# A change to a kernel

A Trainium2 kernel in raw Bass. Each change is traced through the code before it is run; then its result is given, and at the end why.

## The inputs

From the reference program:

~~~python
D_MODEL = 1024
BATCH = 1
SEQ = 256
DEPTH = 2
CHUNK = 64
N_META = 16
N_PAD = CHUNK - N_META
N_MIXERS = 2
RMS_EPS = 1e-6
L2_EPS = 1e-6
GDN_QK_HEADS = 8
GDN_V_HEADS = 16
GDN_HEAD_DIM = 128
GDN_CONV = 4
GDN_KEY_DIM = GDN_QK_HEADS * GDN_HEAD_DIM
GDN_VAL_DIM = GDN_V_HEADS * GDN_HEAD_DIM
GDN_QKV_DIM = 2 * GDN_KEY_DIM + GDN_VAL_DIM
GDN_IN = GDN_QKV_DIM + GDN_VAL_DIM + 2 * GDN_V_HEADS
ML_HEADS = 4
ML_QK_DIM = 128
ML_V_DIM = 256
ML_GATE_CAP = 15.0
ML_QK_TOT = ML_HEADS * ML_QK_DIM
ML_V_TOT = ML_HEADS * ML_V_DIM
ML_IN = 2 * ML_QK_TOT + 2 * ML_V_TOT + 2 * ML_HEADS
FFN_DIM = 2816
FFN_CONV = 3
N_GDN_LAYERS = (DEPTH + 1) // 2
N_ML_LAYERS = DEPTH // 2
CONV_WIDTH = 512
CONV_K = 3
SWA_HEADS = 8
SWA_KV_HEADS = 2
SWA_HEAD_DIM = 64
WINDOW = 128
SWA_BLOCK = 128
GLA_HEADS = 4
GLA_DK = 64
GLA_DV = 128
GLA_GATE_RANK = 16
GLA_GATE_TAU = 16.0
GLA_CHUNK = 64
MLA_HEADS = 4
MLA_Q_RANK = 256
MLA_KV_RANK = 128
MLA_NOPE = 64
MLA_ROPE = 32
MLA_V = 128
MLA_BLOCK = 128
def setup_inputs(seed=0):
    out = dict(first_inputs(seed))
    for name, value in second_inputs(seed + 1).items():
        if name != "x":
            out[name + "_2"] = value
    return out
def setup_inputs(seed=0):
    import zlib
    import numpy as np
    out = dict(_drawn_inputs(seed))
    spreads = {}
    factors = {'ev_sinks_2': 8.0,
     'od_gla_w_gate_2': 3.784,
     'od_gla_b_gate_2': 8.0,
     'od_gla_norm_g_2': 8.0,
     'od_mla_q_norm_g_2': 8.0,
     'od_mla_kv_norm_g_2': 8.0}
    for name, (base, spread) in spreads.items():
        noise = np.random.default_rng([zlib.crc32(name.encode()), seed]).standard_normal(out[name].shape)
        drawn = base * np.exp(spread * noise) if base else spread * noise
        out[name] = __import__('jax').numpy.asarray(drawn.astype(out[name].dtype))
    for name, factor in factors.items():
        out[name] = (out[name] * factor).astype(out[name].dtype)
    return out
~~~

## The kernel

This version passes the check below. Parts that the changes do not touch are left out, as marked.

~~~python
from contextlib import ExitStack
import numpy as np
import concourse.bass as bass
from concourse import mybir
from concourse.alu_op_type import AluOpType as ALU
F32 = mybir.dt.float32
F32R = mybir.dt.float32r
ACT = mybir.ActivationFunctionType
AX = mybir.AxisListType.X
P = 128
D = 1024
KC = D // P
N_META, SEQ = 16, 256
T1 = N_META + SEQ
T2 = SEQ
# ... lines 16 to 18 left out
GK, GV, GD = 8, 16, 128
CHUNKS = ((0, T1 % P), (T1 % P, P), (T1 % P + P, P))
NCH, HEAD_T = len(CHUNKS), T1 % P
LEVELS = [1 << s for s in range(1, HEAD_T.bit_length() - 1)]
NF = NCH - 1
GROWS = 48
# ... lines 25 to 36 left out
AHEAD = 3
# ... lines 38 to 44 left out
    def mark(self, name):
        self.seen += 1
        base, turns = self.loop or (0, 1)
        self.table[name] = (base, self.seen, turns)
        return self.sem, 1
    def repeat(self, turns):
        return _Repeat(self, turns)
    def at(self, name, i=None):
        if not self.counted and name not in self.table:
            return self.sem, 1
        base, seen, turns = self.table[name]
        per_turn = self.table.get(("per turn", base), 0)
        if i is None:
            return self.sem, base + (turns - 1) * per_turn + seen
        return self.sem, i * per_turn + (base + seen)
# ... lines 60 to 93 left out
PHASES = [("gdn_in", "tiles", 48), ("gdn_out", "wide", 16), ("up0", "tiles", 44), ("down0", "wide", 22),
# ... lines 95 to 102 left out
COUNT = {n: c for n, _, c in PHASES}
# ... lines 104 to 142 left out
def lay_out(a):
# ... lines 144 to 151 left out
    ev, od = a["ev_w_in_2"][0], a["od_w_in_2"][0]
# ... lines 153 to 219 left out
def build(nc, stream, params, consts, mla, hs_in, out, table):
# ... lines 221 to 238 left out
    rs, rsr = shared("rs", [P, 2, T1], "rsr", [P, 2, T1])
# ... lines 240 to 245 left out
    big, hf = shared("big", [P, 48, T1], "hf", [P, 48, T1])
# ... lines 247 to 249 left out
    bank = [ctx.enter_context(nc.psum_tensor(f"bank{i}", [P, 512], F32)) for i in range(8)]
    def pv(name, k=0, n=1, rows=P):
        lo = AT[name][0] + k
# ... lines 253 to 264 left out
    bank_free = sem("bank_free")
# ... lines 266 to 268 left out
    def S(phase, engine):
        key = f"{phase}_{engine}"
        if key not in steps:
            steps[key] = Steps(sem(key), table, key)
        return steps[key]
# ... lines 274 to 287 left out
    def split_hi(act, n, i=0):
        s = n % SLOTS
        act.wait_ge(block_loaded[s], i * (16 * 8 // SLOTS) + 16 * (n // SLOTS + 1))
        if n >= SLOTS:
            act.wait_ge(block_used, i * 8 + (n - SLOTS + 1))
        nc.scalar.activation(whi[:, s, :], raw[:, s, :], ACT.Copy).then_inc(hi_split, 1)
# ... lines 294 to 299 left out
    def split_all(engine, split, phase, lo=0, count=None):
        b0 = FIRST_BLOCK[phase] + AHEAD + lo
        n = min(count or COUNT[phase] - lo, NBLOCKS - b0)
        if n >= 16:
            with engine.Fori(0, n // 8) as i:
                for j in range(8):
                    split(engine, b0 + j, i)
        for j in range(n // 8 * 8 if n >= 16 else 0, n):
            split(engine, b0 + j)
# ... lines 309 to 313 left out
    def pe_tiles(pe, phase, g0, name, count=None, meanwhile=lambda k: None):
        b0, n = FIRST_BLOCK[phase], count or COUNT[phase]
        T = width(phase)
        mm = nc.tensor.matmul
        for k in range(KC + 1):
            if k < KC:
                w = slice(k * P, (k + 1) * P)
                pe.wait_ge(*S("norm", "act").at(f"{name}_hi{k}"))
                for j in range(AHEAD):
                    o, s = rhs_out(g0 + j, phase), (b0 + j) % SLOTS
                    if k == 0:
                        pe.wait_ge(block_split, b0 + j + 1)
                        pe.wait_ge(bank_free, g0 + j + 1)
                    mm(o, whi[:, s, w], xs[:, k, 0:T], start=(k == 0), stop=False)
                    mm(o, wlo[:, s, w], xs[:, k, 0:T], start=False, stop=False)
            if k:
                meanwhile(k - 1)
                w = slice((k - 1) * P, k * P)
                pe.wait_ge(*S("norm", "dve").at(f"{name}_lo{k - 1}"))
                for j in range(AHEAD):
                    last = mm(rhs_out(g0 + j, phase), whi[:, (b0 + j) % SLOTS, w], xs[:, KC + k - 1, 0:T], start=False, stop=(k == KC))
                    if k == KC:
                        last.then_inc(block_used, 1)
        def tile(j, i=0):
            g = g0 + j
# ... lines 339 to 343 left out
        turns = (n - AHEAD) // 8
        if turns:
            with pe.Fori(0, turns) as i:
                for j in range(AHEAD, AHEAD + 8):
                    tile(j, i)
        for j in range(AHEAD + turns * 8, n):
# ... lines 350 to 353 left out
        return TB if phase in ("up2", "od_in", "up3") else T2
    def rhs_out(g, phase):
        return bank[g % 8][:, 0:width(phase)]
    def wide_done(engine, phase, m):
        if m < 7:
            engine.wait_ge(*S("wide", "pe").at(f"{phase}_m{m}"))
# ... lines 360 to 366 stand in the diff
        def rows(k, i=None):
            at = k if i is None else i * 8 + k
            lo = n + k if i is None else i * 8 + (n + k)
            pe.wait_ge(block_split, (0 if i is None else i * 8) + (b0 + k + 1))
            ready(pe, k, i)
            for m in range(8):
                if k == 0 and i is None:
                    pe.wait_ge(bank_free, g0 + m + 1)
                    bank_ready(pe, (g0 + m) % 8)
# ... lines 376 to 382 stand in the diff
            with pe.Fori(0, 2) as i:
                for k in range(1, 9):
                    rows(k, i)
            for k in range(17, 22):
                rows(k)
        else:
            for k in range(n):
                rows(k)
# ... lines 391 to 396 left out
    def act_scale(act, name, g, dst, T, count, eps):
        act.wait_ge(*S("norm", "pe").at(name))
        nc.scalar.activation(dst, bank[g % 8][:, 0:T], ACT.Ln, bias=eps, scale=1.0 / count).then_inc(bank_free, 1)
        act.wait_ge(bank_free, 8 + g + 1)
        nc.scalar.activation(dst, dst, ACT.Exp, scale=-0.5).then_inc(*S("norm", "act").mark(f"{name}_scale"))
    def pre_pe(pe, name, g):
        pe_sum(pe, name, g, lambda m: sq[:, m, :], T1)
    def pre_act(act, name, g, ready, meanwhile=lambda: None):
        for m in range(KC):
            ready(act, m)
            nc.scalar.activation(sq[:, m, :], hs[:, m, :], ACT.Square).then_inc(*S("norm", "act").mark(f"{name}_{m}"))
        meanwhile()
        act_scale(act, name, g, rs[:, 0, :], T1, D, eps_1)
        pre_act_hi(act, name)
    def pre_dve(dve, name, row):
        dve.wait_ge(*S("norm", "act").at(f"{name}_scale"))
        for m in range(KC):
            nc.vector.scalar_tensor_tensor(y[:, m, :], hs[:, m, :], pv("norm_w", row * KC + m), rs[:, 0, :],
# ... lines 415 to 423 left out
    def mix_act(act, name, src, n, ready):
        ready(act)
        for k in range(n):
            nc.scalar.activation(hf[:, k, 0:src(k).shape[1]], src(k), ACT.Copy).then_inc(*S("norm", "act").mark(f"{name}_hi{k}"))
    def mix_dve(dve, name, src, n, ready):
        ready(dve)
        for k in range(n):
            T = src(k).shape[1]
# ... lines 432 to 438 stand in the diff
                pe.wait_ge(bank_free, g + 1)
            who, mark, ap = src(m)
            pe.wait_ge(*S("norm", who).at(mark))
            last = nc.tensor.matmul(bank[g % 8][:, 0:T], ones, ap, start=first, stop=last_one)
        if last_one:
            last.then_inc(*S("norm", "pe").mark(name))
    def post_src(name):
# ... lines 446 to 464 stand in the diff
            dve.wait_ge(*S("norm", "act").at(f"{name}_{m}"))
            nc.vector.tensor_scalar(y[:, m, :], bank[(g - 8 + m) % 8][:, 0:T1], pv("norm_w", row * KC + m), None, ALU.mult).then_inc(bank_free, 1)
        scaled(0)
        for m in range(1, FIRST_SUM):
            dve.wait_ge(*S("norm", "act").at(f"{name}_{m}"))
# ... lines 470 to 480 stand in the diff
        dve.wait_ge(*v.at(f"{name}_y{m}"))
        nc.vector.tensor_tensor(hs[:, m, :], hs[:, m, :], y[:, m, :], ALU.add).then_inc(*v.mark(f"{name}_h{m}"))
    def pair_sum(dve, name, m, T):
        v = S("norm", "dve")
        dve.wait_ge(*S("norm", "act").at(f"{name}_{m}"))
        nc.vector.tensor_tensor(sq[:, m, 0:T], sq[:, m - 1, 0:T], sq[:, m, 0:T], ALU.add).then_inc(*v.mark(f"{name}_pair{m}"))
    def pairs_in_wave(pe, name, g, T):
        def src(m):
            return "dve", f"{name}_pair{m}", sq[:, m, 0:T]
        def meanwhile(k):
            if k % 2 == 0 and k:
                sums_pe(pe, name, src, g, ((k - 1, k == 2, False),), T)
            if k == KC - 1:
                sums_pe(pe, name, src, g, ((KC - 1, False, True),), T)
        return meanwhile
# ... lines 496 to 509 left out
    def next_act(act, post, name, row, g, phase):
        for m in range(KC):
            act.wait_ge(*S("norm", "dve").at(f"{post}_h{m}"))
            nc.scalar.activation(xs[:, m, :], hs[:, m, :], ACT.Copy, scale=pv("norm_w", row * KC + m)).then_inc(*S("norm", "act").mark(f"{name}_hi{m}"))
            nc.scalar.activation(sq[:, m, :], hs[:, m, :], ACT.Square).then_inc(*S("norm", "act").mark(f"{name}_{m}"))
            if m == 4:
                split_hi(act, fourth(phase))
        act_scale(act, name, g, rs[:, 0, :], T1, D, eps_1)
# ... lines 518 to 574 left out
    w_bias = head_v[:, 0:8]
    def ffn_act(act, f, g0):
        st, v, b0, c0 = S("ffn", "act"), S("ffn", "dve"), FIRST_BLOCK[f"up{f}"], CONV0[f"up{f}"]
        def pair(j, i, base):
# ... lines 579 to 582 left out
            if f < 2:
# ... lines 584 to 587 left out
                act.wait_ge(bank_free, ii * 8 + (8 + g0 + t + 2))
                o = cv[:, 2 * j, :]
                nc.scalar.activation(o, o, ACT.Silu).then_inc(*st.mark(f"silu{f}_{base}_{j}"))
            else:
                for a in range(2):
# ... lines 593 to 595 left out
                    if a == 0:
                        act.wait_ge(*st.at(f"wb{f}_{base}_{j}0", i))
                        nc.scalar.activation(cv[:, 2 * j, 0:T2], tiles[0][0][:, 0:T2], ACT.Silu, bias=wb).then_inc(*st.mark(f"silu{f}_{base}_{j}"))
                        split_hi(act, b0 + t + 1 + TAIL, ii)
        pairs(act, pair, st)
    def ffn_dve(dve, f, g0):
        st, a_, b0 = S("ffn", "dve"), S("ffn", "act"), FIRST_BLOCK[f"up{f}"]
        T = T1 if f < 2 else T2
        dve.wait_ge(*S("norm", "act").at(f"pre{2 * f + 1}_scale" if f < 2 else f"ln{2 * f - 4}v_scale"))
        def pair(j, i, base):
            t, ii = base + 2 * j, 0 if i is None else i
            tiles = ffn_tiles(f, g0, j, i, base)
            def scaled(a):
                dve.wait_ge(block_used, ii * 8 + (b0 + t + a + 1))
                u = tiles[a][0][:, 0:T]
                nc.vector.tensor_tensor(u, u, rs[:, 0, 0:T], ALU.mult).then_inc(*st.mark(f"u{f}_{base}_{j}{a}"))
# ... lines 612 to 623 left out
    def ffn_pool(pool, f, g0):
        st, T = S("ffn", "pool"), T1 if f < 2 else T2
        def pair(j, i, base):
# ... lines 627 to 635 left out
            else:
                pool.wait_ge(bank_free, ii * 8 + (8 + g0 + base + 2 * j + 2))
# ... lines 638 to 641 left out
    def ffn_ready(f):
        def ready(pe, k, i):
            c = 8 + CONV0[f"up{f}"] + 2 * (k + 1)
            pe.wait_ge(conv_taken, c if i is None else i * 16 + c)
        return ready
    G, _g = {}, 0
# ... lines 648 to 652 left out
        G[name] = _g
        _g += n
    def used_after(phase):
        return FIRST_BLOCK[phase] + COUNT[phase]
    at = lambda ap, c: ap[:, CHUNKS[c][0]:CHUNKS[c][0] + CHUNKS[c][1]]
# ... lines 658 to 694 left out
    G_tok, bias, el, eG, gt = (tabs[:, NCH * GROWS + n * NCH * GV:NCH * GROWS + (n + 1) * NCH * GV] for n in range(5))
# ... lines 696 to 705 left out
    def gates_pe(pe, name, g, cols, base, width, T, rhs, ready):
        w = pv(base, 0, KC * width).rearrange("p (k n) -> p k n", k=KC)
        for n, (lo, m) in enumerate(cols):
            pe.wait_ge(bank_free, g + n + 1)
            for k in range(KC):
                if n == 0:
                    pe.wait_ge(*ready(k))
                last = nc.tensor.matmul(bank[(g + n) % 8][0:m, 0:T], w[:, k, lo:lo + m], rhs(k), start=(k == 0), stop=(k == KC - 1))
            last.then_inc(*S("gates", "pe").mark(f"{name}{n}"))
    def gdn_gates_act(act):
# ... lines 716 to 719 left out
        A(row_x, bank[g % 8][0:GROWS, 0:T1], ACT.Identity, bias=rows("gdn_dt"), scale=rows("gdn_sign")).then_inc(bank_free, 1)
        act.wait_ge(bank_free, 8 + g + 1)
        A(row_t, row_x, ACT.Abs).then_inc(*a_.mark("abs"))
        A(rows("gdn_a_log"), rows("gdn_a_log"), ACT.Exp).then_inc(*a_.mark("ea"))
        act.wait_ge(*a_.at("abs"))
        A(row_t, row_t, ACT.Exp, scale=-1.0).then_inc(*a_.mark("e"))
        act.wait_ge(*a_.at("e"))
        A(row_t, row_t, ACT.Ln, bias=1.0).then_inc(*a_.mark("softplus"))
# ... lines 728 to 744 left out
        lo = AT["gdn_conv"][0]
        W = par[:, lo:lo + 128].rearrange("p (t k) -> p t k", k=4)
        return [(bank[(G["gdn_in"] + 2 * j + a) % 8], 2 * j + a, W[:, i * 8 + (2 * j + a), :]) for a in range(2)]
    def gdn_in_dve(dve):
        st_, g0, b0 = S("gin", "dve"), G["gdn_in"], FIRST_BLOCK["gdn_in"]
        dve.wait_ge(bank_free, 8 + g0)
# ... lines 751 to 755 left out
    def gdn_in_act(act):
        st_, g0, b0, c0 = S("gin", "act"), G["gdn_in"], FIRST_BLOCK["gdn_in"], CONV0["gdn_in"]
        with act.Fori(0, 4) as i, st_.repeat(4):
            for j in range(4):
# ... lines 760 to 765 left out
                act.wait_ge(bank_free, i * 8 + (8 + g0 + 2 * j + 2))
# ... lines 767 to 769 left out
    def z_pe(pe, j):
# ... lines 771 to 774 left out
        else:
            pe.wait_ge(*S("gdn", "act").at(f"z{j - 2}"))
# ... lines 777 to 779 left out
    def z_out_act(act, j):
        act.wait_ge(block_used, Z0 + j + 1)
        nc.scalar.activation(big[:, 32 + j, :], bank[3 + j % 2][:, 0:T1], ACT.Copy).then_inc(*S("gdn", "act").mark(f"z{j}"))
    def gdn_pe(pe):
# ... lines 784 to 787 left out
        pe.wait_ge(bank_free, 8 + G["gdn_out"])
# ... lines 789 to 801 left out
        for c, (lo, n) in enumerate(CHUNKS):
# ... lines 803 to 843 left out
        for k in range(GK):
# ... lines 845 to 853 left out
            if k > 1:
                pe.wait_ge(*a_.at(f"D{k - 2}"))
# ... lines 856 to 1073 left out
    def gdn_banks_read(pe, b):
        pe.wait_ge(*S("gdn", "dve").at(f"f{8 + B_OUT.index(b)}"))
    def gdn_act(act):
# ... lines 1077 to 1085 left out
        A(rk_row, bank[7][0:GROWS, 0:T1], ACT.Ln, bias=con_eps[0:GROWS, 0:1]).then_inc(*a_.mark("rk_ln"))
        act.wait_ge(*a_.at("rk_ln"))
        A(rk_row, rk_row, ACT.Exp, scale=-0.5).then_inc(*a_.mark("rk"))
# ... lines 1089 to 1094 left out
        A(eg_row, bank[1][0:GROWS, 0:T1], ACT.Exp).then_inc(*a_.mark("eg"))
        A(eG, bank[6][:, 144:192], ACT.Exp).then_inc(*a_.mark("eG"))
        A(gt, bank[6][:, 192:240], ACT.Exp).then_inc(*a_.mark("gt"))
# ... lines 1098 to 1100 left out
        A(el, el, ACT.Exp).then_inc(*a_.mark("el"))
# ... lines 1102 to 1108 left out
        for k in range(GK):
# ... lines 1110 to 1115 left out
            for a in range(2):
                for c in (1, 2):
                    w = slice(256 * a + (c - 1) * P, 256 * a + c * P)
                    A(decay[k % 2][:, w], bank[EB[k % 2]][:, w], ACT.Exp, bias=col(bias, c, 2 * k + a)
                      ).then_inc(*a_.mark(f"D{k}" if (a, c) == (1, 2) else f"D{k}_{a}{c}"))
# ... lines 1121 to 1125 left out
            if k == 1:
                split(2)
                act.wait_ge(*m.at("cH"))
                for g in range(2):
                    A(el0[:, g:g + 1], bank[2][:, 256 + g:257 + g], ACT.Exp, bias=st[:, 2 + g:3 + g]).then_inc(*a_.mark("el0" if g else "el0a"))
            if k == 2:
                act.wait_ge(*m.at("cE"))
                for g in range(2):
                    A(D0[:, g * P:(g + 1) * P], bank[2][:, 256 + g * P:384 + g * P], ACT.Exp, bias=st[:, 2 + g:3 + g]).then_inc(*a_.mark("cD" if g else "cDa"))
# ... lines 1135 to 1172 left out
        for g in range(2):
            A(vd0[:, g * P:(g + 1) * P], bank[2][:, 256 + g * P:384 + g * P], ACT.Copy, scale=el0[:, g:g + 1]).then_inc(*a_.mark("vd0" if g else "vd0a"))
# ... lines 1175 to 1192 left out
        for f in range(2):
            act.wait_ge(*m.at(f"X32_{f}"))
            A(x32[f][32:64, :, :], pairs_of(bank[6 + f][32:64, :], 32), ACT.Copy, scale=-1.0).then_inc(*a_.mark(f"x32_{f}"))
# ... lines 1196 to 1199 left out
        for f in range(2):
            act.wait_ge(*m.at(f"X64_{f}"))
            A(x64[f][64:128, 0:8, :], pairs_of(bank[(6, 0)[f]][64:128, :], 64), ACT.Copy, scale=-1.0).then_inc(*a_.mark(f"x64_{f}"))
# ... lines 1203 to 1205 left out
        def row_scale(g):
# ... lines 1207 to 1210 left out
            A(o_row, bank[7][0:GROWS, 0:T1], ACT.Ln, scale=1.0 / GD, bias=con_eps[0:GROWS, 1:2]).then_inc(*a_.mark(f"ln{g}"))
            act.wait_ge(*a_.at(f"ln{g}"))
            A(o_row, o_row, ACT.Exp, scale=-0.5).then_inc(*a_.mark(f"or{g}"))
# ... lines 1214 to 1244 left out
    def gdn_hi(act, k):
        act.wait_ge(*S("gdn", "pe").at(f"P{NSTEP - 1}"))
        act.wait_ge(*S("gdn", "dve").at(f"f{k}"))
        nc.scalar.activation(hf[:, k, :], big[:, 32 + k, :], ACT.Copy).then_inc(*S("norm", "act").mark(f"gdn_hi{k}"))
# ... lines 1249 to 1251 left out
    def gdn_dve(dve):
# ... lines 1253 to 1263 left out
        tt(by_c(bias), tok[:, :, GV:2 * GV], by_c(G_tok), ALU.subtract).then_inc(*v.mark("bias"))
        dve.wait_ge(*v.at("bias"))
        tt(el, bank[6][:, 192:240], bias, ALU.add).then_inc(*v.mark("ela"))
# ... lines 1267 to 1286 left out
        for k in range(GK):
            dve.wait_ge(*a_.at(f"D{k}"))
# ... lines 1289 to 1411 left out
    def gdn_scaled(dve, h, b):
        dve.wait_ge(*S("gdn", "pe").at(f"r{h}"))
        dve.wait_ge(*S("gdn", "pool").at(f"x{h}"))
        nc.vector.scalar_tensor_tensor(big[:, 32 + h, :], bank[b][:, 0:T1], pv("gdn_norm"), big[:, 32 + h, :], ALU.mult, ALU.mult
                                       ).then_inc(*S("gdn", "dve").mark(f"f{h}"))
    def gdn_lo(dve, k):
        dve.wait_ge(*S("norm", "act").at(f"gdn_hi{k}"))
        nc.vector.tensor_tensor(hf[:, 16 + k, :], big[:, 32 + k, :], hf[:, k, :].bitcast(F32), ALU.subtract).then_inc(*S("norm", "dve").mark(f"gdn_lo{k}"))
# ... lines 1420 to 1422 left out
    def gdn_pool(pool):
# ... lines 1424 to 1436 left out
        for k in range(GK):
            pool.wait_ge(*a_.at(f"D{k}"))
# ... lines 1439 to 1480 left out
    def ml_gates_act(act, split):
# ... lines 1482 to 1490 left out
        A(f_row, f_row, ACT.Identity, bias=pv("ml_fb", rows=MH)).then_inc(*s.mark("fb"))
        A(i_row, i_row, ACT.Identity, bias=pv("ml_ib", rows=MH)).then_inc(*s.mark("ib"))
        act.wait_ge(*s.at("fb"))
        A(f_row, f_row, ACT.Tanh, scale=1.0 / GATE_CAP).then_inc(*s.mark("tf"))
        act.wait_ge(*s.at("ib"))
        A(i_row, i_row, ACT.Tanh, scale=1.0 / GATE_CAP).then_inc(*s.mark("i"))
# ... lines 1497 to 1500 left out
        A(s_row, s_row, ACT.Exp, scale=-GATE_CAP).then_inc(*s.mark("ef"))
        act.wait_ge(*s.at("ef"))
        A(s_row, s_row, ACT.Ln, bias=1.0).then_inc(*s.mark("lf"))
        split(2)
    def scan(dve, s, tag, src, other, op, T, meanwhile=lambda n: None):
# ... lines 1506 to 1525 left out
    def ml_gates_dve(dve):
# ... lines 1527 to 1530 left out
        tt(i_row, i_row, rs[0:MH, 0, :], ALU.mult).then_inc(*s.mark("row_i"))
        tt(f_row, f_row, rs[0:MH, 0, :], ALU.mult).then_inc(*s.mark("row_f"))
# ... lines 1533 to 1554 left out
    def ml_sigmoid(act, t):
        a_ = S("ml", "act")
        act.wait_ge(*((bank_free, 8 + G["ml_in"] + t + 1) if t < ML_FIRST else S("ml", "dve").at(f"tile{t}")))
# ... lines 1558 to 1570 left out
    def ml_tile_pe(pe, t):
# ... lines 1572 to 1575 left out
        else:
            pe.wait_ge(*S("ml", "dve").at(f"tile{t - 2}"))
# ... lines 1578 to 1584 left out
        for b, (lo, n) in enumerate(JB):
# ... lines 1586 to 1595 left out
        for b, (lo, n) in enumerate(JB):
# ... lines 1597 to 1648 left out
    def ml_banks_read(pe, b):
# ... lines 1650 to 1657 left out
    def ml_act(act):
# ... lines 1659 to 1661 left out
        def weights(h):
# ... lines 1663 to 1665 left out
            A(em[h % 2], ML_B[:, 0:T1], ACT.Exp, scale=-2.0).then_inc(*a_.mark(f"em{h}"))
            act.wait_ge(*v.at(f"Z{h}"))
            A(zbuf[:, 0:416], zbuf[:, 0:416], ACT.Exp, scale=-1.0).then_inc(*a_.mark(f"Ea{h}"))
            A(zbuf[0:16, 416:432], zbuf[0:16, 416:432], ACT.Exp, scale=-1.0).then_inc(*a_.mark(f"E{h}"))
# ... lines 1670 to 1685 left out
        def scale(h):
            act.wait_ge(*v.at(f"t{h}"))
            A(rden, rden, ACT.Ln, scale=1.0 / MV).then_inc(*a_.mark(f"ln{h}"))
            act.wait_ge(*a_.at(f"ln{h}"))
            A(rden, rden, ACT.Exp, scale=-0.5).then_inc(*a_.mark(f"rs{h}"))
        def high(h):
            for k in (2 * h, 2 * h + 1):
                act.wait_ge(*v.at(f"o{k // 2}{k % 2}"))
                A(hf[:, ML_HALF + k, :], mix[:, k, :], ACT.Copy).then_inc(*S("norm", "act").mark(f"ml_hi{k}"))
# ... lines 1695 to 1717 left out
    def ml_dve(dve):
# ... lines 1719 to 1744 left out
        def scaled(h):
            dve.wait_ge(*a_.at(f"rs{h}"))
            for d in range(2):
                stt(mix[:, 2 * h + d, :], (ML_D, ML_E)[d][:, 0:T1], pv("ml_norm", 2 * h + d), rden, ALU.mult, ALU.mult).then_inc(*v.mark(f"w{h}{d}"))
# ... lines 1749 to 1755 left out
        def low(h):
            for k in (2 * h, 2 * h + 1):
                dve.wait_ge(*S("norm", "act").at(f"ml_hi{k}"))
                tt(hf[:, ML_HALF + 8 + k, :], mix[:, k, :], hf[:, ML_HALF + k, :].bitcast(F32), ALU.subtract
# ... lines 1760 to 1769 left out
        for h in range(MH):
# ... lines 1771 to 1777 left out
            scaled(h)
# ... lines 1779 to 1790 left out
    def ml_pool(pool):
        v, pl = S("ml", "dve"), S("ml", "pool")
        for h in range(MH):
            pool.wait_ge(*v.at(f"P{h}"))
            for b, (lo, n) in enumerate(JB):
                o = pbuf[h % 2][0:n, OFF[b]:OFF[b] + n]
# ... lines 1797 to 1816 stand in the diff
        if phase:
            act.wait_ge(block_used, used_after(PHASE_BEFORE[phase]) - 1)
            nc.scalar.activation(xs[:, 0:KC, T2:TB], alone(beta, 2), ACT.Copy).then_inc(*a_.mark(f"{name}_bhi"))
        for m in range(KC):
            act.wait_ge(*S("norm", "dve").at(f"{name}_c{m}"))
            if phase:
                nc.scalar.activation(xs[:, m, 0:T2], yt(m), ACT.Copy, scale=gain[:, m:m + 1]).then_inc(*a_.mark(f"{name}_hi{m}"))
            nc.scalar.activation(sqt(m), yt(m), ACT.Square).then_inc(*a_.mark(f"{name}v_{m}"))
            if phase and m == 4:
                split_hi(act, fourth(phase))
        act.wait_ge(bank_free, 8 + g + 1)
        act_scale(act, name + "v", g + 1, rs[:, 0, 0:T2], T2, D, eps_ln)
    def ln_dve(dve, n, which, layer, phase, wide, split):
        name, g = f"ln{n}", G[f"lm{n}"]
# ... lines 1831 to 1833 left out
        total = rs[:, 1, 0:T2]
        for m in range(KC):
            wide_done(dve, wide, m)
            stt(yt(m), X(m), ALPHA, bank[(g - 8 + m) % 8][:, 0:T2], ALU.mult, ALU.add).then_inc(*st.mark(f"{name}_y{m}"))
            if 1 <= m < YSUM:
# ... lines 1839 to 1842 left out
            if m == 1:
                nc.vector.memset(w_bias[:, 0:1], 0.0).then_inc(bank_free, 1)
        dve.wait_ge(*st.at(f"{name}_y{KC - 1}"))
        nc.vector.memset(w_bias[:, 0:1], 0.0).then_inc(bank_free, 7)
# ... lines 1847 to 1856 left out
        for m in range(KC):
            stt(yt(m), bank[g % 8][:, 0:T2], -1.0 / D, yt(m), ALU.mult, ALU.add).then_inc(*st.mark(f"{name}_c{m}"))
            if m == KC - 1:
                dve.wait_ge(*st.at(f"{name}_c{m}"))
                nc.vector.memset(w_bias[:, 0:1], 0.0).then_inc(bank_free, 1)
# ... lines 1862 to 1870 left out
    def residual_dve(dve, n, which, layer):
        st = S("norm", "dve")
        dve.wait_ge(*S("norm", "act").at(f"ln{n}v_scale"))
        for m in range(KC):
            nc.vector.scalar_tensor_tensor(yt(m), yt(m), pv(which, 2 * layer * KC + m), rs[:, 0, 0:T2], ALU.mult, ALU.mult
                                           ).then_inc(*st.mark(f"ln{n}_g{m}"))
    def residual_act(act, n, which, layer):
        for m in range(KC):
            act.wait_ge(*S("norm", "dve").at(f"ln{n}_g{m}"))
            nc.scalar.activation(X(m), yt(m), ACT.Identity, bias=pv(which, (2 * layer + 1) * KC + m)).then_inc(*S("norm", "act").mark(f"ln{n}_x{m}"))
    PHASE_BEFORE = {"up2": "ev_out", "od_in": "down2", "up3": "od_out"}
    EV_FIRST = 6
    def ev_in_act(act):
        g0, b0 = G["ev_in"], FIRST_BLOCK["ev_in"]
        for t in range(EV_FIRST):
            split_hi(act, b0 + t + TAIL)
            act.wait_ge(block_used, b0 + t + 1)
            nc.scalar.activation(big[:, 12 + t, 0:T2], bank[(g0 + t) % 8][:, 0:T2], ACT.Copy).then_inc(bank_free, 1)
    OD_KINDS = [(ACT.Identity, 0.125)] * 2 + [(ACT.Identity, 1.0)] * 6 + [(ACT.Silu, 1.0)] * 4 + [(ACT.Identity, 1.0)] * 5
    def od_in_act(act):
        g0, b0, a_, v = G["od_in"], FIRST_BLOCK["od_in"], S("od", "act"), S("od", "dve")
        for t, (fn, scale) in enumerate(OD_KINDS):
# ... lines 1893 to 1895 left out
            nc.scalar.activation(wb, bk[:, T2:T2 + 1], ACT.Copy, scale=scale).then_inc(*a_.mark(f"wb{t}"))
            act.wait_ge(*a_.at(f"wb{t}"))
            nc.scalar.activation(big[:, t, 0:T2], bk[:, 0:T2], fn, scale=scale, bias=wb).then_inc(bank_free, 1)
    def od_in_dve(dve):
        g0, b0, v = G["od_in"], FIRST_BLOCK["od_in"], S("od", "dve")
        dve.wait_ge(*S("norm", "act").at("ln1v_scale"))
        for t in range(COUNT["od_in"]):
            u = bank[(g0 + t) % 8][:, 0:T2]
            dve.wait_ge(block_used, b0 + t + 1)
            nc.vector.tensor_tensor(u, u, rs[:, 0, 0:T2], ALU.mult).then_inc(*v.mark(f"u{t}"))
# ... lines 1906 to 1920 left out
    def attn_pe(pe, ph, units, vtok, meanwhile=lambda n: None):
# ... lines 1922 to 1952 left out
    def attn_act(act, ph, U, sink, slot, meanwhile=lambda n: None):
        m, v, a_ = S(ph, "pe"), S(ph, "dve"), S(ph, "act")
        A = nc.scalar.activation
        for n in range(QB):
            W = 128 * (n + 1)
            for us in halves(U):
                act.wait_ge(*v.at(f"e{n}_{us[0]}"))
                if sink:
                    es = st8(2)[:, us[0]:us[-1] + 1]
                    A(es, es, ACT.Exp).then_inc(*a_.mark(f"es{n}_{us[0]}"))
                for u in us:
                    p = probs[:, u * W:(u + 1) * W]
                    A(p, p, ACT.Exp, bias=st8(1)[:, u:u + 1]).then_inc(*a_.mark(f"e{n}_{u}"))
# ... lines 1966 to 1974 left out
    def attn_dve(dve, ph, U, scale, mask, sink, meanwhile=lambda n: None):
# ... lines 1976 to 2016 left out
    def swa_scores(pe, j):
# ... lines 2018 to 2020 left out
        if j == 0:
            pe.wait_ge(bank_free, 8 + G["ev_out"])
# ... lines 2023 to 2052 left out
    def ev_tile_pe(pe, j):
        n = FIRST_BLOCK["ev_in"] + j
        pe.wait_ge(block_split, n + 1)
        if j < EV_FIRST + 2:
            pe.wait_ge(bank_free, 8 + G["ev_out"])
        else:
            pe.wait_ge(*S("ev", "act" if j < 16 and j % 2 == 0 else "dve").at(f"tile{j - 2}"))
# ... lines 2060 to 2062 left out
    def even_banks_read(pe, b):
        if b in (4, 5):
            pe.wait_ge(*S("ev", "dve").at(f"tile{12 + b}"))
    def even_pe(pe):
        ev_tile_pe(pe, 6)
        pe.wait_ge(bank_free, 8 + G["ev_out"])
# ... lines 2069 to 2089 left out
    def even_act(act):
# ... lines 2091 to 2093 left out
        def tile(j):
            split_hi(act, b0 + j + TAIL)
            if j < 14 and j % 2 == 0:
                act.wait_ge(block_used, b0 + j + 1)
                A(cv[:, (j - 6) // 2, 0:T2], bank[4][:, 0:T2], ACT.Copy).then_inc(*S("ev", "act").mark(f"tile{j}"))
        def exps(j):
# ... lines 2100 to 2102 left out
            for i in range(len(us)):
                p = swa_p[j][:, i * W:(i + 1) * W]
                A(p, p, ACT.Exp, bias=swa_s(j, 1)[:, i:i + 1]).then_inc(*a_.mark(f"e{j}_{i}"))
            A(swa_s(j, 2), swa_s(j, 2), ACT.Exp).then_inc(*a_.mark(f"e{j}"))
# ... lines 2107 to 2115 left out
        def high(k):
            A(hf[:, k, 0:T2], mix[:, k, 0:T2], ACT.Copy).then_inc(*S("norm", "act").mark(f"ev_hi{k}"))
# ... lines 2118 to 2139 left out
        for t in range(4):
            tile(14 + t)
            act.wait_ge(*S("ev", "dve").at(f"tile{14 + t}"))
            high(4 + t)
    def even_dve(dve):
# ... lines 2145 to 2148 left out
        def tile(j):
            split_lo(dve, b0 + j + TAIL)
            if j < 14 and j % 2:
                z = cv[:, (j - 7) // 2, 0:T2]
                dve.wait_ge(block_used, b0 + j + 1)
                dve.wait_ge(*S("ev", "act").at(f"tile{j - 1}"))
# ... lines 2155 to 2199 left out
        def low(k):
            dve.wait_ge(*S("norm", "act").at(f"ev_hi{k}"))
            tt(hf[:, 8 + k, 0:T2], mix[:, k, 0:T2], hf[:, k, 0:T2].bitcast(F32), ALU.subtract).then_inc(*S("norm", "dve").mark(f"ev_lo{k}"))
# ... lines 2203 to 2263 left out
    def gla_keys_act(act, parts):
        A, v, a_ = nc.scalar.activation, S("gla", "dve"), S("gla", "act")
        for part in parts:
            if part == 0:
                act.wait_ge(*v.at("dq"))
                A(QG, QG, ACT.Exp).then_inc(*a_.mark("qg"))
            act.wait_ge(*v.at(f"k{part}"))
            if part < PH:
                A(KG[part], KG[part], ACT.Exp, scale=-1.0).then_inc(*a_.mark(f"k{part}"))
            else:
                A(KP[part - PH], KP[part - PH], ACT.Exp, scale=-1.0).then_inc(*a_.mark(f"k{part}a"))
                A(QP[part - PH], QP[part - PH], ACT.Exp).then_inc(*a_.mark(f"k{part}"))
# ... lines 2276 to 2298 left out
    def odd_pe(pe):
        m, v, a_ = S("gla", "pe"), S("gla", "dve"), S("gla", "act")
        mm = nc.tensor.matmul
        pe.wait_ge(bank_free, 8 + G["od_out"])
# ... lines 2303 to 2325 left out
    def odd_act(act):
        m, a_ = S("gla", "pe"), S("gla", "act")
        A = nc.scalar.activation
        act.wait_ge(bank_free, 8 + G["od_out"])
# ... lines 2330 to 2333 left out
        for t in range(2):
            A(LA[:, t, :], bank[0][:, t * T2:(t + 1) * T2], ACT.Identity, bias=pv("gla_b", t)).then_inc(*a_.mark(f"x{t}"))
# ... lines 2336 to 2338 left out
        A(LB, LB, ACT.Exp, scale=-1.0).then_inc(*a_.mark("e"))
        act.wait_ge(*a_.at("e"))
        A(LB, LB, ACT.Ln, bias=1.0).then_inc(*a_.mark("ln"))
# ... lines 2342 to 2349 left out
        for h in range(4):
            act.wait_ge(*m.at(f"ss{h}"))
            A(gs[h], bank[3 + h][:, 0:T2], ACT.Ln, scale=1.0 / 128, bias=eps_1).then_inc(*a_.mark(f"l{h}"))
        for h in range(4):
            act.wait_ge(*a_.at(f"l{h}"))
            A(gs[h], gs[h], ACT.Exp, scale=-0.5).then_inc(*a_.mark(f"r{h}"))
    def odd_dve(dve):
# ... lines 2357 to 2359 left out
        dve.wait_ge(*a_.at("ln"))
# ... lines 2361 to 2387 left out
    def odd_pool(pool):
        a_, pl = S("gla", "act"), S("gla", "pool")
        pool.wait_ge(bank_free, 8 + G["od_out"])
# ... lines 2391 to 2436 left out
    def mla_norm_act(act):
# ... lines 2438 to 2440 left out
        for n, name in enumerate(("q", "kv")):
            A(crs[n], bank[3 + n][:, 0:T2], ACT.Ln, scale=1.0 / (256, 128)[n], bias=eps_1).then_inc(*a_.mark(f"l{name}"))
        for n, name in enumerate(("q", "kv")):
            act.wait_ge(*a_.at(f"l{name}"))
            A(crs[n], crs[n], ACT.Exp, scale=-0.5).then_inc(*a_.mark(f"r{name}"))
# ... lines 2446 to 2488 left out
    eps_1 = con_eps[:, 0:1]
# ... lines 2490 to 2493 left out
    def mix_ready(name):
        return lambda pe, k, i: pe.wait_ge(*S("norm", "dve").at(f"{name}_lo{k}"))
# ... lines 2496 to 2518 left out
    def _(act):
        act.wait_ge(hs_loaded, 16)
        act.wait_ge(*S("init", "pool").at("epsq"))
        nc.scalar.preload_act_table_set(LN_EXP)
        pre_act(act, "pre0", G["pre0"], lambda act, m: None, lambda: [split_hi(act, n) for n in range(AHEAD)])
        act.wait_ge(loaded, 32)
        gdn_gates_act(act)
        nc.scalar.preload_act_table_set(SILU)
        gdn_in_act(act)
# ... lines 2528 to 2552 stand in the diff
        ev_in_act(act)
        nc.scalar.preload_act_table_set(LN_EXP)
        even_act(act)
        split_all(act, split_hi, "ev_out", 1)
        nc.scalar.preload_act_table_set(LN_EXP)
# ... lines 2558 to 2561 left out
        split_all(act, split_hi, "down2", 1)
        nc.scalar.preload_act_table_set(LN_EXP)
        ln_act(act, 1, "ln_ffn", 0, 'od_in')
        act.wait_ge(block_used, used_after("down2"))
# ... lines 2566 to 2571 left out
        mix_act(act, "od", mix2, 8, odd_done)
        split_all(act, split_hi, "od_out", 1)
# ... lines 2574 to 2578 left out
        split_all(act, split_hi, "down3", 1)
# ... lines 2580 to 2583 left out
    def _(dve):
        nc.vector.memset(rs[:, 0, 0:1], 0.0).then_inc(bank_free, 8)
        nc.vector.memset(rs[:, 1, 0:1], 0.0).then_inc(conv_taken, 8)
        dve.wait_ge(loaded, 32)
        for n in range(AHEAD):
# ... lines 2589 to 2598 left out
        split_all(dve, split_lo, "down0", 1, COUNT["down0"] - 2)
        post_dve(dve, "post1", G["post1"], 3, lambda: split_lo(dve, used_after("down0") + AHEAD - 1))
        next_dve(dve, "post1", "pre2", 4, "ml_in")
        ml_gates_dve(dve)
        ml_dve(dve)
        split_all(dve, split_lo, "ml_out", 1, COUNT["ml_out"] - 2)
        post_dve(dve, "post2", G["post2"], 5, lambda: split_lo(dve, used_after("ml_out") + AHEAD - 1))
        next_dve(dve, "post2", "pre3", 6, "up1")
        ffn_dve(dve, 1, G["up1"])
        split_all(dve, split_lo, "down1", 1, COUNT["down1"] - 2)
        post_dve(dve, "post3", G["post3"], 7, lambda: split_lo(dve, used_after("down1") + AHEAD - 1))
        last_dve(dve, "post3", "b2")
        split_all(dve, split_lo, "ev_in", 1, EV_FIRST)
        even_dve(dve)
        split_all(dve, split_lo, "ev_out", 1, COUNT["ev_out"] - 2)
        ln_dve(dve, 0, "ln_mix", 0, 'up2', "ev_out", lambda: split_lo(dve, used_after("ev_out") + AHEAD - 1))
        ffn_dve(dve, 2, G["up2"])
        residual_dve(dve, 0, "ln_mix", 0)
        split_all(dve, split_lo, "down2", 1, COUNT["down2"] - 2)
        ln_dve(dve, 1, "ln_ffn", 0, 'od_in', "down2", lambda: split_lo(dve, used_after("down2") + AHEAD - 1))
        od_in_dve(dve)
        odd_dve(dve)
        mix_dve(dve, "od", mix2, 8, odd_done)
        split_all(dve, split_lo, "od_out", 1, COUNT["od_out"] - 2)
        ln_dve(dve, 2, "ln_mix", 1, 'up3', "od_out", lambda: split_lo(dve, used_after("od_out") + AHEAD - 1))
        ffn_dve(dve, 3, G["up3"])
        residual_dve(dve, 2, "ln_mix", 1)
        split_all(dve, split_lo, "down3", 1)
        ln_dve(dve, 3, "ln_ffn", 1, None, "down3", lambda: split_lo(dve, used_after("down3") + AHEAD - 1))
        residual_dve(dve, 3, "ln_ffn", 1)
    @block.tensor
    def _(pe):
        pe.wait_ge(loaded, 32)
        pre_pe(pe, "pre0", G["pre0"])
        gates_pe(pe, "gdn", G["gdn_g"], ((0, GROWS),), "gdn_gates", GROWS, T1, xk, lambda k: S("norm", "dve").at(f"pre0_x{k}"))
        pe_tiles(pe, "gdn_in", G["gdn_in"], "pre0", 32)
# ... lines 2635 to 2665 stand in the diff
    ctx.close()
INPUTS = ["stream", "params", "consts", "mla", "hs"]
def kernel(**inputs):
    import concourse.bacc as bacc
    from concourse.bass_utils import run_bass_kernel_spmd
    table = {}
# ... lines 2672 to 2679 left out
    return np.ascontiguousarray(result.reshape(P, KC, T2).transpose(2, 1, 0).reshape(1, T2, D))
~~~

## The check

Each version is built for the chip and then run in the instruction-level simulator with its race detector on. The run must end, and the outputs must be finite and agree with the reference within bounds. A version can fail by a data race, a semaphore race, a deadlock, NaN or inf, wrong values, a read of memory that it has not written, or a refusal by the build. The simulator fills memory that was never written with NaN and refuses most reads of bytes that still belong to an earlier tile.

## Change 1, to the kernel above

~~~diff
--- before.py
+++ after.py
@@ -360,7 +360,7 @@
         else:
             engine.wait_ge(block_used, used_after(phase))
     ML_HALF = 24
-    def pe_wide(pe, phase, g0, ready, bank_ready=lambda pe, b: None, meanwhile=lambda m: None):
+    def pe_wide(pe, phase, g0, ready, bank_ready=lambda pe, b: None):
         b0, n = FIRST_BLOCK[phase], COUNT[phase]
         T = T1 if b0 < FIRST_BLOCK["ev_in"] else T2
         up = ML_HALF if phase == "ml_out" else 0
@@ -376,7 +376,6 @@
                 last = three(rhs_out(g0 + m, phase), (b0 + k) % SLOTS, m, hf[:, up + at, 0:T], hf[:, up + lo, 0:T], k == 0, k == n - 1)
                 if i is None and k == n - 1 and m < 7:
                     last.then_inc(*S("wide", "pe").mark(f"{phase}_m{m}"))
-                    meanwhile(m)
             last.then_inc(block_used, 1)
         if n == 22:
             rows(0)
@@ -432,7 +431,11 @@
             dve.wait_ge(*S("norm", "act").at(f"{name}_hi{k}"))
             nc.vector.tensor_tensor(hf[:, n + k, 0:T], src(k), hf[:, k, 0:T].bitcast(F32), ALU.subtract
                                     ).then_inc(*S("norm", "dve").mark(f"{name}_lo{k}"))
-    FIRST_SUM = 5
+    FIRST_SUM = 3
+    def keep_clock(pe, g, n):
+        pe.wait_ge(bank_free, g + 1)
+        for _ in range(n):
+            nc.tensor.matmul(bank[g % 8][:, 0:T2], hf[:, 0, 0:P], hf[:, 1, 0:T2], start=True, stop=True)
     def sums_pe(pe, name, src, g, parts, T):
         for m, first, last_one in parts:
             if first:
@@ -446,19 +449,19 @@
         def src(m):
             return ("dve", f"{name}_sum{FIRST_SUM - 1}", sq[:, 0, :]) if m == 0 else ("act", f"{name}_{m}", sq[:, m, :])
         return src
-    def post_in_row(pe, name, g):
-        def meanwhile(m):
-            if m == 6:
-                sums_pe(pe, name, post_src(name), g, ((0, True, False), (FIRST_SUM, False, False)), T1)
-        return meanwhile
     def post_pe(pe, name, g):
-        sums_pe(pe, name, post_src(name), g, ((6, False, False), (7, False, True)), T1)
+        sums_pe(pe, name, post_src(name), g, ((3, True, False), (4, False, False), (0, False, False), (5, False, False),
+                                              (6, False, False), (7, False, True)), T1)
+        keep_clock(pe, g + 1, 16)
     def post_act(act, name, g, phase):
         for m in range(KC):
             wide_done(act, phase, m)
             nc.scalar.activation(sq[:, m, :], bank[(g - 8 + m) % 8][:, 0:T1], ACT.Square).then_inc(*S("norm", "act").mark(f"{name}_{m}"))
-        act.wait_ge(bank_free, 8 + g)
-        act_scale(act, name, g, rs[:, 1, :], T1, D, eps_1)
+        split_hi(act, used_after(phase) + AHEAD - 1)
+        act.wait_ge(*S("norm", "pe").at(name))
+        nc.scalar.activation(rs[:, 1, :], bank[g % 8][:, 0:T1], ACT.Ln, bias=eps_1, scale=1.0 / D).then_inc(*S("norm", "act").mark(f"{name}_ln"))
+        act.wait_ge(*S("norm", "act").at(f"{name}_ln"))
+        nc.scalar.activation(rs[:, 1, :], rs[:, 1, :], ACT.Exp, scale=-0.5).then_inc(*S("norm", "act").mark(f"{name}_scale"))
     def post_dve(dve, name, g, row, split):
         v = S("norm", "dve")
         def scaled(m):
@@ -470,11 +473,14 @@
             if m > 1:
                 dve.wait_ge(*v.at(f"{name}_sum{m - 1}"))
             nc.vector.tensor_tensor(sq[:, 0, :], sq[:, 0, :], sq[:, m, :], ALU.add).then_inc(*v.mark(f"{name}_sum{m}"))
-        for m in range(1, KC):
+        for m in range(1, AHEAD + 2):
             scaled(m)
         split()
+        for m in range(AHEAD + 2, KC):
+            scaled(m)
         dve.wait_ge(bank_free, 8 + g)
         dve.wait_ge(*S("norm", "act").at(f"{name}_scale"))
+        nc.vector.memset(w_bias[:, 0:1], 0.0).then_inc(bank_free, 1)
     def add_y(dve, name, m):
         v = S("norm", "dve")
         nc.vector.tensor_tensor(y[:, m, :], y[:, m, :], rs[:, 1, :], ALU.mult).then_inc(*v.mark(f"{name}_y{m}"))
@@ -1797,20 +1803,16 @@
                 nc.gpsimd.tensor_tensor(o, o, cn("upto")[0:n, 0:n], ALU.mult).then_inc(*pl.mark(f"P{h}" if b == 2 else f"P{h}{b}"))
     X = lambda k: hs[:, k, N_META:T1]
     yt, sqt = (lambda m: y[:, m, 0:T2]), (lambda m: sq[:, m, 0:T2])
-    YSUM = 4
+    YSUM = 3
     def ln_src(name):
         def src(m):
             return ("dve", f"{name}_ysum{YSUM - 1}", rs[:, 1, 0:T2]) if m == 0 else ("dve", f"{name}_y{m}", yt(m))
         return src
-    def ln_in_row(pe, n):
-        name, g = f"ln{n}", G[f"lm{n}"]
-        def meanwhile(m):
-            if m == 6:
-                sums_pe(pe, name + "m", ln_src(name), g, ((0, True, False), (YSUM, False, False)), T2)
-        return meanwhile
     def ln_pe(pe, n):
         name, g = f"ln{n}", G[f"lm{n}"]
-        sums_pe(pe, name + "m", ln_src(name), g, ((YSUM + 1, False, False), (6, False, False), (7, False, True)), T2)
+        sums_pe(pe, name + "m", ln_src(name), g, ((0, True, False), (3, False, False), (4, False, False), (5, False, False),
+                                                  (6, False, False), (7, False, True)), T2)
+        keep_clock(pe, g + 1, 8)
     def ln_act(act, n, which, layer, phase):
         name, g, a_ = f"ln{n}", G[f"lm{n}"], S("norm", "act")
         gain, beta = (pv(which, (2 * layer + s) * KC, KC) for s in range(2))
@@ -2528,25 +2530,25 @@
         nc.scalar.preload_act_table_set(LN_EXP)
         gdn_act(act)
         gdn_mix_act(act)
-        split_all(act, split_hi, "gdn_out", 0)
+        split_all(act, split_hi, "gdn_out", 0, COUNT["gdn_out"] - 1)
         nc.scalar.preload_act_table_set(LN_EXP)
         post_act(act, "post0", G["post0"], "gdn_out")
         next_act(act, "post0", "pre1", 2, G["pre1"], "up0")
         nc.scalar.preload_act_table_set(SILU)
         ffn_act(act, 0, G["up0"])
-        split_all(act, split_hi, "down0", 1)
+        split_all(act, split_hi, "down0", 1, COUNT["down0"] - 2)
         nc.scalar.preload_act_table_set(LN_EXP)
         post_act(act, "post1", G["post1"], "down0")
         next_act(act, "post1", "pre2", 4, G["pre2"], "ml_in")
         ml_in_act(act)
         ml_act(act)
-        split_all(act, split_hi, "ml_out", 1)
+        split_all(act, split_hi, "ml_out", 1, COUNT["ml_out"] - 2)
         nc.scalar.preload_act_table_set(LN_EXP)
         post_act(act, "post2", G["post2"], "ml_out")
         next_act(act, "post2", "pre3", 6, G["pre3"], "up1")
         nc.scalar.preload_act_table_set(SILU)
         ffn_act(act, 1, G["up1"])
-        split_all(act, split_hi, "down1", 1)
+        split_all(act, split_hi, "down1", 1, COUNT["down1"] - 2)
         nc.scalar.preload_act_table_set(LN_EXP)
         post_act(act, "post3", G["post3"], "down1")
         last_act(act, "post3", "b2")
@@ -2635,31 +2637,31 @@
         gdn_pe(pe)
         in_wave = lambda name: pairs_in_wave(pe, name, G[name], T1)
         ln_wave = lambda n: pairs_in_wave(pe, f"ln{n}v", G[f"lv{n}"], T2)
-        pe_wide(pe, "gdn_out", G["gdn_out"], mix_ready("gdn"), gdn_banks_read, post_in_row(pe, "post0", G["post0"]))
+        pe_wide(pe, "gdn_out", G["gdn_out"], mix_ready("gdn"), gdn_banks_read)
         post_pe(pe, "post0", G["post0"])
         pe_tiles(pe, "up0", G["up0"], "pre1", None, in_wave("pre1"))
-        pe_wide(pe, "down0", G["down0"], ffn_ready(0), meanwhile=post_in_row(pe, "post1", G["post1"]))
+        pe_wide(pe, "down0", G["down0"], ffn_ready(0))
         post_pe(pe, "post1", G["post1"])
         pe_tiles(pe, "ml_in", G["ml_in"], "pre2", ML_FIRST, in_wave("pre2"))
         ml_pe(pe)
-        pe_wide(pe, "ml_out", G["ml_out"], mix_ready("ml"), ml_banks_read, meanwhile=post_in_row(pe, "post2", G["post2"]))
+        pe_wide(pe, "ml_out", G["ml_out"], mix_ready("ml"), ml_banks_read)
         post_pe(pe, "post2", G["post2"])
         pe_tiles(pe, "up1", G["up1"], "pre3", None, in_wave("pre3"))
-        pe_wide(pe, "down1", G["down1"], ffn_ready(1), meanwhile=post_in_row(pe, "post3", G["post3"]))
+        pe_wide(pe, "down1", G["down1"], ffn_ready(1))
         post_pe(pe, "post3", G["post3"])
         pe_tiles(pe, "ev_in", G["ev_in"], "b2", EV_FIRST)
         even_pe(pe)
-        pe_wide(pe, "ev_out", G["ev_out"], mix_ready("ev"), even_banks_read, meanwhile=ln_in_row(pe, 0))
+        pe_wide(pe, "ev_out", G["ev_out"], mix_ready("ev"), even_banks_read)
         ln_pe(pe, 0)
         pe_tiles(pe, "up2", G["up2"], "ln0", None, ln_wave(0))
-        pe_wide(pe, "down2", G["down2"], ffn_ready(2), meanwhile=ln_in_row(pe, 1))
+        pe_wide(pe, "down2", G["down2"], ffn_ready(2))
         ln_pe(pe, 1)
         pe_tiles(pe, "od_in", G["od_in"], "ln1", None, ln_wave(1))
         odd_pe(pe)
-        pe_wide(pe, "od_out", G["od_out"], mix_ready("od"), meanwhile=ln_in_row(pe, 2))
+        pe_wide(pe, "od_out", G["od_out"], mix_ready("od"))
         ln_pe(pe, 2)
         pe_tiles(pe, "up3", G["up3"], "ln2", None, ln_wave(2))
-        pe_wide(pe, "down3", G["down3"], ffn_ready(3), meanwhile=ln_in_row(pe, 3))
+        pe_wide(pe, "down3", G["down3"], ffn_ready(3))
         ln_pe(pe, 3)
         for k in range(KC):
             ln_wave(3)(k)
~~~

### Trace

1. Hunks in order.
 - `pe_wide` loses `meanwhile`.
 - `FIRST_SUM` goes 5 to 3; `keep_clock` is new: it waits on `bank_free`, reads `hf[:, 0]` and `hf[:, 1]`, and writes `bank[g % 8]`.
 - `post_in_row` goes; `post_pe` issues all sums and 16 extra matmuls.
 - `post_act` takes one late `split_hi`, and its Ln marks `{name}_ln` instead of incrementing `bank_free`.
 - `post_dve` splits after `scaled(4)`, and a memset of `w_bias[:, 0:1]` increments `bank_free`.
 - `YSUM` goes 4 to 3; `ln_in_row` goes; `ln_pe` issues all sums and 8 extra matmuls.
 - Four ACT `split_all` counts fall by one; the PE call sites lose `meanwhile`.

2. Does the post sum still cover eight terms once? The DVE loop is now m = 1, 2: `sq[:, 0]` becomes terms 0+1, then 0+1+2, marked `sum2`. `post_src(0)` names `sum{FIRST_SUM - 1}`, which is `sum2`. PE takes 3 (start), 4, 0, 5, 6, 7 (stop). That is 0..2 plus 3..7, complete. Only the first part has `first=True`, so the `has_written` bits are cleared once, as the Trainium skill's PSUM page asks of an accumulation group.

3. Does the first sum overwrite a bank that is still read? Bank g%8 holds wide tile 0. PE waits `bank_free >= g+1`. The count stands at g before `scaled(0)`, whose increment makes g+1. `scaled(0)` itself waits for ACT's square 0, so both readers are done.

4. `keep_clock(pe, g + 1, 16)`: the wait is `bank_free >= g+2`, met by `scaled(1)`, which waits for ACT's square 1. Bank (g+1)%8 held wide tile 1 and is free by then. ACT's Ln reads bank g%8, a different bank. Later groups in that bank are PE writes too, and the Trainium skill's TensorE page says matmuls start and complete in program order. A later group starts with `start=True`, so the junk is overwritten, and its reader waits on a later PE mark.

5. The operands: `hf[:, 0, 0:P]` is 128 columns, `hf[:, 1, 0:T2]` is 256 columns, and the output is 256 fp32, or 1 KiB of a 2 KiB bank. Both are SBUF views of the type the wide matmuls use. Who wrote them? For gdn, `gdn_hi` writes k = 0, 1 over the full width; for ev and od, `mix_act` or `high` writes 0:T2. The down phases consume rows 0 and 1 as `hf[:, up + at]` with `up` 0. For `ml_out`, `up` is 24, so rows 0 and 1 hold whatever the mLSTM phase left; the bytes were written at the latest by the earlier down phase. The result is never read. Whether the builder objects to an fp32r view over bytes last written as F32 is not shown.

6. Can someone write `hf[:, 0:2]` while the extra matmuls read it? After post0, FFN work in the printed lines waits `block_used` past tiles of the next phase, incremented by PE after `keep_clock`. `ev_in_act` writes rows 12 on, and `od_in_act` row 0 depends on `u0`, which waits `block_used`. Before post2, the last writers of rows 0 and 1 lie in left-out ML lines; PE has waited for `ml_lo7` by then. No printed writer overlaps.

7. `bank_free` bookkeeping in post. Before: eight `scaled` increments to g+8, then ACT's Ln to g+9. Now: DVE waits 8+g, waits `{name}_scale`, then the memset increments to g+9. The scale mark comes from Exp, after `{name}_ln`, so bank g has been read. After posts 0 to 2 the next ACT increment belongs to `act_scale` of the pre norm, whose squares wait for `{post}_h{m}`, issued by DVE after the memset and dependent on the y marks. Could that ACT increment overtake the memset's? The skill says ScalarE and VectorE queues are strict FIFO, and the h adds follow the memset on DVE; the increments keep one order. With pre at g+1, its wait for 8+(g+1)+1 = g+10 is exact.

8. Removing `act.wait_ge(bank_free, 8 + g)`: did it protect `rs[:, 1, :]`? PE's sum mark requires DVE's `sum2`, which follows every earlier DVE reader of `rs`. ACT's Ln waits for that PE mark. The in-place Exp waits for `{name}_ln`, so the same-engine read after write has its semaphore.

9. The memset target. `w_bias` is `head_v[:, 0:8]`; FFN uses it only for f ≥ 2 in printed lines, and `ln_dve` already clears column 0. At posts 0 to 3 the wide phase has ended, so gdn or ml users of `head_v` are behind the scale chain. The allocation of `head_v` is left out; nothing printed keeps a live value there.

10. Split counts. `down0` has 22: formerly `lo=1` gave n = 21, blocks F+4..F+24. Now n = 20, F+4..F+23, and `split_hi(used_after + 2)` is F+24. For `gdn_out`, n was 16, F+3..F+18; now 15, F+3..F+17, plus F+18. With n = 15 the Fori vanishes and all are unrolled with i = 0. The order of blocks on ACT is unchanged, before `fourth(phase)`.

11. Deadlock through the late split? ACT does squares 0..7, then the split. Square 7 waits only `used_after(phase)`, a PE count that does not need block F+24. DVE does `scaled(1..4)`, then `split_lo`, which may wait for ACT's split; ACT up to there waits for no DVE step of post. PE's sums wait on squares and `sum2`, both before DVE's split. `keep_clock` needs only `scaled(1)`. PE reaches the next tiles after DVE's `scaled(5..7)` can run. No cycle appears.

12. Layer norm. `YSUM` 3 gives `ysum2` for 0..2, and parts 0, 3, 4, 5, 6, 7 complete it. Bank g waits g+1, given by the memset at m = 1. `keep_clock` waits g+2; the next increment is 7, to g+8, after y7, so DVE has read all eight banks. It writes bank g+1, while DVE centres from bank g. The variance sum later starts that bank afresh on PE. The lines that form `ysum` are left out, but they are bounded by `YSUM`, and `ln_src` follows it.

13. Weighing. The riskiest new access is the `keep_clock` write to bank (g+1)%8, closed by `pe.wait_ge(bank_free, g + 1)` with g already raised by one. Next is the moved `bank_free` increment, closed by the `_scale` wait. Remaining doubt lies in the unseen placement of `head_v` and the contents of `hf` rows 0 and 1 in the ML phase. The forecast is a pass.

Verdict before the run: it passes the check (chance of passing: 82 in 100).

### Result

The version read memory that it had not written, or went out of bounds.

~~~text
RuntimeError: Attempt to read data for sbuf tensor hf (id: 25) accessed memory that's potentially conflicting with
  - big (line 227, 
~~~

## Trying a fix

The message names a read of `hf` (id 25) over bytes that still belong to `big`, allocated at line 227; the rest is cut, so neither row nor time is given. `shared` lays both tensors over the same bytes. The change added `keep_clock`, which always reads `hf` rows 0 and 1. Those rows are `hf` operands for every wide phase with `up` 0. For `ml_out`, `up` is 24: the operands are rows 24 to 39. At post2 rows 0 and 1 were likely last written through `big` by left-out ML lines, so step 5's belief in the earlier down phase's bytes fails. The repair must supply live `hf` rows: `ML_HALF` and `ML_HALF + 1`, written by `high(0)` and just read by `ml_out`. Passing the row from the post2 call leaves the other seven uses, whose rows are sound, alone.

~~~diff
--- before.py
+++ after.py
@@ -433,8 +433,8 @@
                                     ).then_inc(*S("norm", "dve").mark(f"{name}_lo{k}"))
     FIRST_SUM = 3
-    def keep_clock(pe, g, n):
+    def keep_clock(pe, g, n, up=0):
         pe.wait_ge(bank_free, g + 1)
         for _ in range(n):
-            nc.tensor.matmul(bank[g % 8][:, 0:T2], hf[:, 0, 0:P], hf[:, 1, 0:T2], start=True, stop=True)
+            nc.tensor.matmul(bank[g % 8][:, 0:T2], hf[:, up, 0:P], hf[:, up + 1, 0:T2], start=True, stop=True)
     def sums_pe(pe, name, src, g, parts, T):
         for m, first, last_one in parts:
@@ -450,8 +450,8 @@
             return ("dve", f"{name}_sum{FIRST_SUM - 1}", sq[:, 0, :]) if m == 0 else ("act", f"{name}_{m}", sq[:, m, :])
         return src
-    def post_pe(pe, name, g):
+    def post_pe(pe, name, g, up=0):
         sums_pe(pe, name, post_src(name), g, ((3, True, False), (4, False, False), (0, False, False), (5, False, False),
                                               (6, False, False), (7, False, True)), T1)
-        keep_clock(pe, g + 1, 16)
+        keep_clock(pe, g + 1, 16, up)
     def post_act(act, name, g, phase):
         for m in range(KC):
@@ -2646,5 +2646,5 @@
         ml_pe(pe)
         pe_wide(pe, "ml_out", G["ml_out"], mix_ready("ml"), ml_banks_read)
-        post_pe(pe, "post2", G["post2"])
+        post_pe(pe, "post2", G["post2"], ML_HALF)
         pe_tiles(pe, "up1", G["up1"], "pre3", None, in_wave("pre3"))
         pe_wide(pe, "down1", G["down1"], ffn_ready(1))
~~~

At post2 the extra matmuls read rows 24 and 25, which `ml_out` has just read as `hf`, in the same columns. The next writers, likely the up1 products, should wait for PE tiles issued after `keep_clock`, so no overlap is expected. No count or space changes. What remains is a fault hidden behind this one: a left-out early writer of `hf`, the `head_v` memset, or the moved `bank_free` increment. These seem less likely than a pass. Chance of passing: 82 in 100.

The patched version passed the check.

The pass bears out that the refused read was post2's, since the patch alters only that call's rows; that left-out ML lines wrote rows 0 and 1 through `big` stays a guess, and so does the wait of the up1 writers. The patched version was not run on a chip. It cures the cross-name read, keeps all 16 extra matmuls and adds no wait. The other seven calls passed with rows 0 and 1, so no further place needs mending.

## Why change 1 failed

The deciding rule is the checker's: most reads of bytes held under one name through the other are refused, this matmul's among them. Before the change no printed matmul read `hf` outside the rows its own phase had awaited.

On a chip (not run) the bytes are the same SBUF. A matmul with `start=True` overwrites the product in bank (g+1)%8 before anybody reads it, so no printed line would turn this read into a wrong output.

The trace in hindsight. Step 5 met the place and passed over it. It left open only whether an fp32r view over F32 bytes is accepted, and took bytes written once, under any name, to satisfy the check. The check's text refuses most reads of bytes that still belong to an earlier tile, and `shared("big", ..., "hf", ...)` shows two names on one space.

Printed warnings were `ML_HALF = 24`, `up = ML_HALF if phase == "ml_out" else 0`, and ML writes to `hf` from row 24 only in the printed lines. These made post2 the one call whose operand rows PE had not just consumed. An ML write to rows 0 and 1 through `big` is not printed, so the failure was a strong risk there rather than provable.

Step 13 named that doubt but ranked it below a bank access that was already closed. The patched version leaves the counts of steps 7, 10 and 12 as they were, and it passes.

To carry over. When added filler matmuls read a buffer that shares bytes with another name, check at each call site, above all one where the operand rows are offset, that those exact rows were last written under the name being read, even if the product is discarded.
